# A change to a kernel

A Trainium2 kernel in raw Bass. Each change is traced through the code before it is run; then its result is given, and at the end why.

## The inputs

From the reference program:

~~~python
D_MODEL = 2048
BATCH = 1
SEQ = 256
DEPTH = 2
DEC_BATCH = 8
DEC_SEQ = 16
PAST_LEN = 128
CHUNK = 64
N_EVEN = (DEPTH + 1) // 2
N_ODD = DEPTH // 2
EPS = 1e-6
A_HEADS = 4
A_WIDTH = D_MODEL
A_HEAD_DIM = A_WIDTH // A_HEADS
GMLP_CHUNK = 128
B_HEADS = 8
B_DK = D_MODEL // B_HEADS
B_DV = D_MODEL // B_HEADS
B_WIDTH = B_HEADS * B_DV
ROPE_BASE = 10000.0
C_HEADS = 8
C_DK = D_MODEL // C_HEADS
C_DV = 2 * C_DK
C_WIDTH = C_HEADS * C_DV
GLA_RANK = 16
GLA_GATE_NORM = 16.0
GLA_BLOCK = 16
E_SPLITS = [A_WIDTH, A_WIDTH, A_WIDTH, B_HEADS * B_DK, B_HEADS * B_DK, B_WIDTH, B_WIDTH]
E_IN = sum(E_SPLITS)
E_MIX = A_WIDTH + B_WIDTH
O_SPLITS = [C_HEADS * C_DK, C_HEADS * C_DK, C_WIDTH, C_WIDTH, GLA_RANK]
O_IN = sum(O_SPLITS)
O_MIX = C_WIDTH
kernel_name = 'streaming_gmlp_retnet_gla_adaln'
_drawn_inputs = setup_inputs
def setup_inputs(seed: int = 0) -> dict:
    key = jax.random.key(seed)
    ks = jax.random.split(key, 24)
    f32 = jnp.float32
    nrm = lambda k, shape, s: jax.random.normal(k, shape, f32) * s
    return {
        'x_prompt': nrm(ks[0], (BATCH, SEQ, D_MODEL), 1.0),
        'x_sample': nrm(ks[1], (DEC_BATCH, DEC_SEQ, D_MODEL), 1.0),
        'state_ret': nrm(ks[2], (N_EVEN, DEC_BATCH, B_HEADS, B_DK, B_DV), B_DK ** -0.5),
        'state_gla': nrm(ks[3], (N_ODD, DEC_BATCH, C_HEADS, C_DK, C_DV), C_DK ** -0.5),
        'c_prompt': nrm(ks[4], (BATCH, D_MODEL), 1.0),
        'c_sample': nrm(ks[5], (DEC_BATCH, D_MODEL), 1.0),
        'norm_g': 1.0 + nrm(ks[6], (DEPTH, D_MODEL), 0.02),
        'w_mod': nrm(ks[7], (DEPTH, D_MODEL, 3 * D_MODEL), D_MODEL ** -0.5),
        'b_mod': nrm(ks[8], (DEPTH, 3 * D_MODEL), 0.02),
        'w_in_e': nrm(ks[9], (N_EVEN, D_MODEL, E_IN), D_MODEL ** -0.5),
        'gmlp_ln_g': 1.0 + nrm(ks[10], (N_EVEN, A_WIDTH), 0.02),
        'gmlp_ws': nrm(ks[11], (N_EVEN, A_HEADS, GMLP_CHUNK, GMLP_CHUNK), GMLP_CHUNK ** -0.5),
        'gmlp_bs': 1.0 + nrm(ks[12], (N_EVEN, A_HEADS, GMLP_CHUNK), 0.02),
        'ret_norm_g': 1.0 + nrm(ks[13], (N_EVEN, B_DV), 0.02),
        'w_out_e': nrm(ks[14], (N_EVEN, E_MIX, D_MODEL), E_MIX ** -0.5),
        'w_in_o': nrm(ks[15], (N_ODD, D_MODEL, O_IN), D_MODEL ** -0.5),
        'w_gk2': nrm(ks[16], (N_ODD, GLA_RANK, C_HEADS * C_DK), GLA_RANK ** -0.5),
        'b_gk': nrm(ks[17], (N_ODD, C_HEADS * C_DK), 0.02),
        'gla_norm_g': 1.0 + nrm(ks[18], (N_ODD, C_DV), 0.02),
        'w_out_o': nrm(ks[19], (N_ODD, O_MIX, D_MODEL), O_MIX ** -0.5),
        'final_g': 1.0 + nrm(ks[20], (D_MODEL,), 0.02),
    }
def setup_inputs(seed=0):
    import zlib
    import numpy as np
    out = dict(_drawn_inputs(seed))
    spreads = {}
    factors = {'gmlp_ln_g': 23.303,
     'gmlp_bs': 19.395,
     'ret_norm_g': 27.508,
     'b_gk': 4.852,
     'gla_norm_g': 100.645,
     'final_g': 23.025}
    for name, (base, spread) in spreads.items():
        noise = np.random.default_rng([zlib.crc32(name.encode()), seed]).standard_normal(out[name].shape)
        drawn = base * np.exp(spread * noise) if base else spread * noise
        out[name] = __import__('jax').numpy.asarray(drawn.astype(out[name].dtype))
    for name, factor in factors.items():
        out[name] = (out[name] * factor).astype(out[name].dtype)
    return out
~~~

## The kernel

This version passes the check below. Parts that the changes do not touch are left out, as marked.

~~~python
from contextlib import ExitStack
import numpy as np
import concourse.bass as bass
from concourse import mybir
from concourse.alu_op_type import AluOpType as ALU
F32 = mybir.dt.float32
F32R = mybir.dt.float32r
U8 = mybir.dt.uint8
ACT = mybir.ActivationFunctionType
P = 128
D = 2048
KT = D // P
NB = 8
LS = 16
NT = 3
NTOK = NT * P
SMP = 2 * P
W = 512
PAST = 128
A_HEADS, B_HEADS, C_HEADS = 4, 8, 8
DK = 256
DVB, DVC = 256, 512
KH = DK // P
RANK = 16
# ... lines 25 to 31 left out
NSLOT = 4
GK = 2
LEAD = 16
AHEAD = 3
# ... lines 36 to 46 left out
def build(nc, a, consts, outs):
# ... lines 48 to 56 left out
    with ExitStack() as ctx:
# ... lines 58 to 65 left out
        SC = bank("scores", [P, W])
        OB = [bank("mixed0", [P, W]), bank("mixed1", [P, W])]
# ... lines 68 to 70 left out
        hT = [sb("hT_hi", [P, KT, NTOK], F32R), sb("hT_lo", [P, KT, NTOK], F32R)]
# ... lines 72 to 96 left out
        hf = [carve(2560 + NTOK * i, NTOK) for i in range(2)]
        crow = carve(3584, D)
        cTf, cth = carve(10100, KT, NC9), carve(10244, KT, NC9)
        ws_nat, ws_diag = carve(512, A_HEADS, P), carve(1024, A_HEADS, P)
        wsT_all = carve(8704, A_HEADS, 2, P)
        bsT = carve(9728, 2, A_HEADS)
        va, ug, wz = carve(0, NT, W), carve(1536, NT, W), carve(3072, NT, W)
# ... lines 104 to 108 left out
        hc_all, hc = carve(1280, B_HEADS, 16), carve(1408, 16)
        ret_g = carve(1424, DVB)
        qkr = carve(1680, NT, W)
        qkT = carve(3216, 2 * KH, NTOK)
        swp = carve(4752, W)
        sTb = carve(5264, W)
        vb, wb = carve(5776, NT, DVB), carve(6544, NT, DVB)
        onb = carve(7312, NT, DVB)
# ... lines 117 to 120 left out
        smask = carve(C0 + 128, NTOK)
        gla_g = carve(C0 + 512, W)
        parity = carve(C0 + 1024, 2)
        lrT = carve(C0 + 1026, NTOK)
        wlr_raw, koc = carve(C0 + 1410, KT, RANK), carve(C0 + 1410, DK)
        gkw = carve(0, DK)
        eb, bend = carve(256, KH, NB), carve(272, KH)
        qkTc = carve(276, 2 * KH, NTOK)
        onc = carve(276, NT, W)
        bb = carve(1812, KH, NTOK)
        ktok = carve(1812, NT, DK)
        qd, kd = carve(2580, KH, NTOK), carve(3348, KH, NTOK)
        lev = [carve(4116, KH, 2 * P), carve(4628, KH, 2 * P)]
        pstc = carve(4116, KH, DVC)
        ee = carve(5140, KH, NTOK)
        vc = carve(5908, NT, W)
        wc = [carve(7444, W), carve(7956, W), carve(3348, W)]
        sTc = carve(8468, W)
        flat = [t[:, :, :].rearrange("p a b -> p (a b)")[:, 0:KT * RANK].rearrange("p (k c) -> p k c", k=KT) for t in yT]
# ... lines 140 to 146 stand in the diff
            ln_in wcur_done va_done va_out mix_full mix_done z_tanh y_done yb_full yb_hi yb_lo g_in x_added
            rt_const rot_done qkT_full qkT_done sc_full sT_done kd_done qm_done v_done o_full o_done
            pst_full pst_done pst_out up_full up_done
            gl_const lrw_in lrw_hi lrw_done lrT_full ones_done lrT_done gkw_in gk_full gk_ln
# ... lines 151 to 161 left out
        def acc_ready(eng, t, ai, r, j=3):
            if t < 2:
                eng.wait_ge(s["acc_full"], 2 * ai + t + 1)
            else:
                eng.wait_ge(s["w_used"], 4 * r + (j + 1 + LEAD))
        def turn_bank(q, wide):
            return (T[0], T[1], OB[0], OB[1])[q] if wide else T[q % 2]
# ... lines 169 to 225 left out
        def apart(eng):
            eng.sem_inc(s["passed"], 1)
# ... lines 228 to 233 left out
        def _(sp):
            def load(r, j, src):
# ... lines 236 to 238 left out
                for k in range(GK):
                    dst, part = raw[j][:, k, :], src[:, k]
                    if len(part.shape) == 3:
                        dst = dst.rearrange("p (s n) -> p s n", s=2)
                    sp.dma_start(dst, part).then_inc(raw_in[j], 16)
# ... lines 244 to 247 left out
            def start():
                sp.dma_start(crow[0:1, :], a["c_prompt"]).then_inc(s["c_in"], 16)
                sp.dma_start(crow[1:NC9, :], a["c_sample"]).then_inc(s["c_in"], 16)
# ... lines 251 to 270 left out
            def gmlp(h, hh, r, ai, before):
                for q, part in enumerate((1, 0)):
                    for g in range(2 * NSLOT):
                        k, rr, j = GK * g, r + (4 * q + g // 2), 2 * (g % 2)
# ... lines 275 to 293 left out
            def finish():
                for t in range(NT):
                    sp.wait_ge(s["final_done"], t + 1)
                    dst = y_s.rearrange("b l d -> (b l) d") if t == 2 else y_p[0, P * t:P * t + P, :]
                    sp.dma_start(dst, x[:, t, :]).then_inc(s["y_out"], 16)
                sp.wait_ge(s["y_out"], 16 * NT)
                sp.wait_ge(s["va_out"], 16 * A_HEADS)
                sp.wait_ge(s["pst_out"], 16 * (B_HEADS + C_HEADS))
                for i in range(NST):
                    sp.wait_ge(st_out[i], 16 * (B_HEADS + 2 * C_HEADS))
# ... lines 304 to 306 left out
        def _(pool):
            def start():
# ... lines 309 to 313 left out
                pool.affine_select(out=ident[:, :], in_=ident[:, :], compare_op=ALU.not_equal, fill=1.0, base=0,
                                   pattern=[[-1, P]], channel_multiplier=1).then_inc(s["ident_done"], 1)
                pool.dma_start(sel[:, :], consts["sel"]).then_inc(s["const_in"], 16)
                pool.memset(qmask[:, :, :, :], 0.0)
                pool.memset(ws_diag, 0.0).then_inc(s["ws_zero"], 1)
                pool.dma_start(x[:, 0:2, :], a["x_prompt"][0].rearrange("(t p) d -> p t d", p=P)).then_inc(s["x_in"], 16)
                pool.dma_start(x[:, 2, :], a["x_sample"].rearrange("b l d -> (b l) d")).then_inc(s["x_in"], 16)
                pool.dma_start(ws_nat, a["gmlp_ws"][0].rearrange("h t s -> t h s")).then_inc(s["ws_in"], 16)
                pool.wait_ge(s["ws_zero"], 1)
                for b in range(NB):
                    pool.dma_start(ws_diag[LS * b:LS * b + LS, :, LS * b:LS * b + LS],
                                   a["gmlp_ws"][0, :, 0:LS, 0:LS].rearrange("h t s -> t h s")).then_inc(s["ws_in"], 16)
                    pool.dma_start(bsT[LS * b:LS * b + LS, 1, :],
                                   a["gmlp_bs"][0, :, 0:LS].rearrange("h t -> t h")).then_inc(s["bs_in"], 16)
                pool.dma_start(bsT[:, 0, :], a["gmlp_bs"][0].rearrange("h t -> t h")).then_inc(s["bs_in"], 16)
            def rsqrt(n):
                pool.wait_ge(s["ms_done"], n)
                pool.tensor_tensor(rstd, ms, neg_half, ALU.pow).then_inc(s["rstd_done"], 1)
            def modulation(layer):
                if layer == 0:
# ... lines 334 to 340 stand in the diff
                    mod_rows(layer, mh, i)
                    for q in range(2):
                        for k in range(done, (4, 8, 12, 16)[2 * i + q]):
                            pool.wait_ge(s["hT_hi_done"], layer * KT + k + 1)
                            pool.tensor_tensor(hT[1][:, k, :], hf[k % 2], hT[0][:, k, :].bitcast(F32),
                                               ALU.subtract).then_inc(s["hT_done"], 1)
# ... lines 347 to 350 left out
            def mod_rows(layer, mh, i):
                for q in range(2):
                    at_least(pool, s["sel_full"], mh * 2 + (12 * layer + q - 1) + LEAD)
                    apart(pool)
                    pool.dma_start(modsb[q][BROW:BROW + 1, :], b_m[layer:layer + 1, bass.ds(mh * (2 * W) + q * W, W)])\
                        .then_inc(rows_in[q], 16)
# ... lines 357 to 363 stand in the diff
            def gmlp(h, hh, r, ai, before):
                mod_rows(1, h, hh)
                at_least(pool, s["va_done"], h * NT + LEAD)
                apart(pool)
                pool.dma_start(ln_g, a["gmlp_ln_g"][0, bass.ds(h * W, W)].partition_broadcast(P)).then_inc(s["ln_in"], 16)
                rsqrt(h + 2)
                pool.wait_ge(s["va_done"], h * NT + NT + LEAD)
# ... lines 371 to 377 stand in the diff
                    pool.wait_ge(gate_out[q], 32 * (layer + 1))
                pool.wait_ge(s["yb_full"], yi)
                if kind == "gl":
                    pool.wait_ge(s["pst_out"], kb * 4 + (16 * (B_HEADS + 2)))
# ... lines 382 to 392 left out
            def ret_setup():
                pool.wait_ge(s["x_added"], NT * O_RT + LEAD)
                for dst, src in ((cs, consts["cos"]), (sn, consts["sin"]), (mask01, consts["mask01"]),
                                 (hc_all, consts["hc"]), (ret_g, a["ret_norm_g"][0].partition_broadcast(P))):
                    pool.dma_start(dst, src).then_inc(s["rt_const"], 16)
                for dst, src in ((smask, consts["scan_mask"]), (parity, consts["parity"]),
                                 (gla_g, a["gla_norm_g"][0].partition_broadcast(P))):
                    pool.dma_start(dst, src).then_inc(s["gl_const"], 16)
                pool.dma_start(wlr_raw, w_o[:, :, 12288:12288 + RANK]).then_inc(s["lrw_in"], 16)
# ... lines 402 to 412 left out
                pool.dma_start(state[c % NST][:, :].rearrange("p (b v) -> p b v", b=n), piece(src, h, c))\
                    .then_inc(st_in[c % NST], 16)
            def st_store(piece, dst, h, c, sc, n):
                pool.wait_ge(s["up_done"], sc * 2 + 2)
# ... lines 417 to 423 stand in the diff
                    for kt in range(KH):
                        last = pool.tensor_copy(dst[:, kt], qv[:, kt])
                last.then_inc(s["qm_done"], 1)
            def ret(h, r, ai, oi, before):
                for c in range(CH_RT):
# ... lines 429 to 435 stand in the diff
                    .then_inc(s["pst_out"], 16)
                for c in range(CH_RT):
# ... lines 438 to 444 stand in the diff
                pool.memset(lrT[0:32, :], 1.0).then_inc(s["ones_done"], 1)
                gate_weights(0)
            def gate_weights(h):
                pool.dma_start(gkw[0:RANK, :], a["w_gk2"][0, :, bass.ds(h * DK, DK)]).then_inc(s["gkw_in"], 16)
                pool.dma_start(gkw[RANK:RANK + 1, :], a["b_gk"][:, bass.ds(h * DK, DK)]).then_inc(s["gkw_in"], 16)
            def gla(h, r, ai, oi, before):
                for c in range(NST):
# ... lines 452 to 458 stand in the diff
                    gate_weights(h + 1)
                pool.wait_ge(s["pst_done"], h * KH + (B_HEADS + KH))
                apart(pool)
                pool.dma_start(gla_p[0, 0, bass.ds(h, 1)].rearrange("o (k p) v -> p (o k) v", p=P), pstc)\
                    .then_inc(s["pst_out"], 16)
                for c in range(CH_GL):
                    st_store(gla_piece, gla_s[0], h, c, h * CH_GL + (N_RT + c), 2)
                    if 1 <= c <= NST:
                        pool.wait_ge(st_out[c - 1], h * 32 + 16 * (B_HEADS + 1))
                        apart(pool)
# ... lines 469 to 482 stand in the diff
        def _(act):
            def split(r, j):
                jj, rr = (j + AHEAD) % NSLOT, r + (j + AHEAD) // NSLOT
                act.wait_ge(raw_in[jj], 32 * rr + 32)
                at_least(act, s["w_used"], 4 * r + j + LEAD)
                act.activation(whi[jj][:, :, :], raw[jj][:, :, :], ACT.Copy).then_inc(s["hi_ready"], 1)
# ... lines 489 to 491 left out
            def start():
                lead(act, [s["modsb_done"]])
                act.wait_ge(s["cT_full"], 1)
                act.activation(cth, SC[:, 0:KT * NC9].rearrange("p (k c) -> p k c", k=KT), ACT.Tanh,
                               scale=0.5).then_inc(s["th_done"], 1)
                for j in range(AHEAD):
                    act.wait_ge(raw_in[j], 32)
                    act.activation(whi[j][:, :, :], raw[j][:, :, :], ACT.Copy).then_inc(s["hi_ready"], 1)
# ... lines 500 to 505 stand in the diff
                def gate_rows(mh, q):
                    act.wait_ge(s["sel_full"], mh * 2 + (12 * layer + q + 1) + LEAD)
                    at_least(act, gate_out[q], (mh - 4) * 16 + 32 * layer)
                    act.activation(gsb[q][0:NC9, :], OB[q][0:NC9, :], ACT.Copy).then_inc(s["sel_done"], 1)
                def pair(mh, gate, before):
                    for q in range(2):
                        last = (before, 1) if q == 0 else (mh, 0)
                        for g in range(2 * NSLOT):
# ... lines 514 to 521 left out
                            if layer == 0 and n in (10, 12):
                                act.wait_ge(s["wsT_full"], n // 2 - 4)
                                act.activation(wsT_all[:, :, n // 2 - 5, :],
                                               acc[:, 2, :].rearrange("p (h t) -> p h t", h=A_HEADS),
                                               ACT.Copy).then_inc(s["wsT_done"], 1)
# ... lines 527 to 532 left out
                def prompt_block(k):
                    if k < KT:
                        act.wait_ge(s["xT_full"], layer * KT + k + 1)
                        at_least(act, s["hT_done"], layer * KT + k - 1)
                        act.activation(hf[k % 2][:, 0:SMP], acc[:, k % 2, 0:SMP], ACT.Identity,
                                       scale=modT[:, KT + k, 0:1], bias=modT[:, k, 0:1]).then_inc(s["h_prompt"], 1)
                    if k:
                        act.wait_ge(s["h_done"], layer * KT + k)
                        act.activation(hT[0][:, k - 1, :], hf[(k - 1) % 2], ACT.Copy).then_inc(s["hT_hi_done"], 1)
# ... lines 542 to 546 left out
            def turned(before, q0, wide=False):
                kind, h, yi, yb = before
                for q in (q0, q0 + 1):
                    src = turn_bank(q, wide)[:, 0:NTOK].rearrange("p (o n) -> p o n", o=1)
                    act.wait_ge(s["yb_full"], yi + (q + 1))
                    act.activation(yT[0][:, bass.ds(yb + q, 1), :],
                                   src, ACT.Copy, scale=0.5).then_inc(s["yb_hi"], 1)
            def ret_state(before):
                act.wait_ge(s["pst_full"], before[1] + 1)
# ... lines 556 to 562 stand in the diff
                    if before and q == 0:
                        turned(before, 0)
                        turned(before, 2)
                        act.wait_ge(s["va_out"], before[1] * 16 + 16)
                    splits(rr + 2)
# ... lines 568 to 574 stand in the diff
                    act.activation(modsb[q][0:CROW, :], OB[q][0:CROW, :], ACT.Copy).then_inc(s["modsb_done"], 1)
                splits(r + 8)
                splits(r + 9)
                for t in range(NT):
                    acc_ready(act, t, ai + 2, r + 9)
                    act.activation(wz[:, t, :], acc[:, t, :], ACT.Tanh, scale=0.5).then_inc(s["z_tanh"], 1)
# ... lines 581 to 597 left out
            def ret(h, r, ai, oi, before):
# ... lines 599 to 611 left out
                for t in range(NT):
                    acc_ready(act, t, ai, r + 1)
                    act.activation(qkr[:, t, :], acc[:, t, :], ACT.Copy).then_inc(acc_out[t], 1)
                split(r + 2, 0)
                split(r + 2, 1)
                for t in range(NT):
# ... lines 618 to 620 left out
                    act.activation(qkT[:, :, P * t:P * t + P], T[t % 2][:, :].rearrange("p (q n) -> p q n", q=4),
                                   ACT.Copy).then_inc(s["qkT_done"], 1)
# ... lines 623 to 625 left out
                for t in range(NT):
                    acc_ready(act, t, ai + 1, r + 3)
                    if t == 0:
                        act.wait_ge(s["y_done"], h * NT + Z_RT + LEAD)
# ... lines 630 to 637 stand in the diff
                act.wait_ge(s["pst_out"], 16 * B_HEADS)
            def gla(h, r, ai, oi, before):
                split(r, 0)
                split(r, 1)
                for kt in range(KH):
                    act.wait_ge(s["gk_full"], h * KH + (kt + 1) + LEAD)
                    act.activation(ee[:, kt, :], OB[kt][:, 0:NTOK], ACT.Abs)
# ... lines 645 to 655 left out
                for t in range(NT):
                    acc_ready(act, t, ai, r + 1)
                    act.activation(vc[:, t, :], acc[:, t, :], ACT.Copy).then_inc(acc_out[t], 1)
                act.wait_ge(s["dif_done"], h * 2 + 1)
                act.wait_ge(s["x_added"], oi * NT + LEAD)
                for sign, dst in ((GATE, qd), (-GATE, kd)):
                    act.activation(dst[:, :, 0:SMP], ee[:, :, 0:SMP], ACT.Exp, scale=sign)
                    last = act.activation(dst[:, :, SMP:NTOK], bb[:, :, SMP:NTOK], ACT.Exp, scale=sign)
# ... lines 664 to 668 left out
                for kt in range(KH):
                    act.activation(ee[:, kt, 0:SMP], bb[:, kt, 0:SMP], ACT.Exp, scale=-GATE, bias=bend[:, kt:kt + 1])
                act.activation(ee[:, :, SMP:NTOK], ee[:, :, SMP:NTOK], ACT.Exp, scale=-GATE)
                act.activation(eb, bb[:, :, SMP:NTOK].rearrange("p k (b l) -> p k b l", l=LS)[:, :, :, LS - 1],
                               ACT.Exp, scale=GATE).then_inc(s["exp_done"], 1)
                for t in range(NT):
                    act.wait_ge(s["qkT_full"], h * NT + (B_HEADS * NT + t + 1))
                    v = T[t % 2][:, :].rearrange("p (q n) -> p q n", q=4)
                    act.activation(qkTc[:, 0:KH, P * t:P * t + P], v[:, 0:KH, :], ACT.Copy, scale=DK ** -0.5)
                    act.activation(qkTc[:, KH:2 * KH, P * t:P * t + P], v[:, KH:2 * KH, :], ACT.Copy)\
# ... lines 679 to 691 left out
                act.activation(koc, T[1][:, 0:DK], ACT.Copy, scale=parity[:, 1:2]).then_inc(s["kt_done"], 1)
                split(r + 3, 2)
                split(r + 3, 3)
                for t in range(NT):
                    acc_ready(act, t, ai + 1, r + 3)
                    act.activation(vc[:, t, :], acc[:, t, :], ACT.Copy).then_inc(acc_out[t], 1)
                split(r + 4, 0)
                for kt in range(KH):
                    act.wait_ge(s["pst_full"], h * KH + (B_HEADS + kt + 1))
                    act.activation(pstc[:, kt, :], T[kt][:, :], ACT.Copy).then_inc(s["pst_done"], 1)
# ... lines 702 to 704 left out
                for t in range(NT):
# ... lines 706 to 708 left out
                    act.activation(wc[t], acc[:, t, :], ACT.Tanh, scale=0.5).then_inc(s["z_tanh"], 1)
# ... lines 710 to 719 left out
        def _(dve):
            def split(r, j):
                jj, rr = (j + AHEAD) % NSLOT, r + (j + AHEAD) // NSLOT
                dve.wait_ge(s["hi_ready"], 4 * rr + (jj + 1))
                dve.tensor_tensor(wlo[jj][:, :, :], raw[jj][:, :, :], whi[jj][:, :, :].bitcast(F32),
                                  ALU.subtract).then_inc(s["lo_ready"], 1)
# ... lines 726 to 728 left out
            def start():
# ... lines 730 to 739 left out
                dve.scalar_tensor_tensor(out=cT[:, :, LOROW:LOROW + NC9], in0=cTf, scalar=0.5,
                                         in1=cT[:, :, 0:NC9].bitcast(F32), op0=ALU.mult,
                                         op1=ALU.subtract).then_inc(s["cT_done"], 1)
                for j in range(AHEAD):
                    dve.wait_ge(s["hi_ready"], j + 1)
                    dve.tensor_tensor(wlo[j][:, :, :], raw[j][:, :, :], whi[j][:, :, :].bitcast(F32),
                                      ALU.subtract).then_inc(s["lo_ready"], 1)
# ... lines 747 to 770 left out
            def modulation(layer):
                def layer_norm():
                    if layer == 0:
                        dve.wait_ge(s["ws_in"], 16 * (1 + NB))
                        dve.memset(ws_nat[0:64, :, 64:P], 0.0).then_inc(s["ws_masked"], 1)
                        dve.wait_ge(s["bs_in"], 16 * (1 + NB))
                        dve.drain()
                        norm(4, None, 0)
                    else:
# ... lines 780 to 785 stand in the diff
                    last.then_inc(s["diag_done"], 1)
                def selected(mh, q):
                    dve.wait_ge(s["sel_full"], mh * 2 + (12 * layer + q + 1) + LEAD)
                    dve.tensor_copy(modT[:, bass.ds(mh * 8 + 4 * q, 4), :],
                                    OB[q][:, 0:40].rearrange("p (c n) -> p c n", c=4)).then_inc(s["sel_done"], 1)
                def pair(mh, gate, before):
# ... lines 792 to 808 left out
                    if not gate:
                        dve.wait_ge(s["x_in"], 32)
# ... lines 811 to 813 left out
                def sample_block(k):
                    dve.wait_ge(s["h_prompt"], layer * KT + k + 1)
                    hs = hf[k % 2][:, SMP:NTOK].rearrange("p (b l) -> p b l", b=NB)
                    dve.tensor_tensor(hs, acc[:, k % 2, SMP:NTOK].rearrange("p (b l) -> p b l", b=NB),
# ... lines 818 to 821 left out
            def turned(before, q0, wide=False):
                kind, h, yi, yb = before
                for q in (q0, q0 + 1):
                    src = turn_bank(q, wide)[:, 0:NTOK].rearrange("p (o n) -> p o n", o=1)
                    dve.wait_ge(s["yb_hi"], yi + (q + 1))
                    dve.scalar_tensor_tensor(out=yT[1][:, bass.ds(yb + q, 1), :],
                                             in0=src, scalar=0.5,
                                             in1=yT[0][:, bass.ds(yb + q, 1), :].bitcast(F32),
                                             op0=ALU.mult, op1=ALU.subtract).then_inc(s["yb_lo"], 1)
            def silu(z0, th, z):
                for t in range(NT):
                    dve.wait_ge(s["z_tanh"], z0 + (t + 1))
                    dve.scalar_tensor_tensor(out=th(t), in0=th(t), scalar=1.0, in1=z(t),
                                             op0=ALU.add, op1=ALU.mult).then_inc(acc_out[t], 1)
            def mod_selected(mh, q):
                dve.wait_ge(s["sel_full"], mh * 2 + (12 + q + 1) + LEAD)
                dve.tensor_copy(modT[:, bass.ds(mh * 8 + 4 * q, 4), :],
                                SC[:, 40 * q:40 * q + 40].rearrange("p (c n) -> p c n", c=4)).then_inc(s["sel_done"], 1)
            def gmlp(h, hh, r, ai, before):
# ... lines 841 to 863 left out
                for t in range(NT):
                    dve.tensor_tensor(va[:, t, :], va[:, t, :], ln_g, ALU.mult).then_inc(s["va_done"], 1)
# ... lines 866 to 932 left out
            def ret(h, r, ai, oi, before):
# ... lines 934 to 947 left out
                for t in range(NT):
# ... lines 949 to 960 left out
                    dve.tensor_tensor(o[:, :, 0, :], o[:, :, 0, :], sv[:, :, 0, :], ALU.subtract)
# ... lines 962 to 973 left out
                for n, (c0, c1) in enumerate(((0, 256), (256, 384), (384, 512))):
                    last = dve.scalar_tensor_tensor(out=sTb[:, c0:c1], in0=SC[:, c0:c1],
                                                    scalar=hc[:, HC_PW + n:HC_PW + n + 1], in1=mask01[:, c0:c1],
                                                    op0=ALU.mult, op1=ALU.mult)
# ... lines 978 to 986 stand in the diff
            def level_diff(n):
                w = 64 << n
                v = lev[n % 2].rearrange("p k (n w) -> p k n w", w=w)
                b = bb[:, :, 0:SMP].rearrange("p k (n w) -> p k n w", w=w)
                for kt in range(KH):
                    last = dve.tensor_tensor(v[:, kt], b[:, kt],
                                             b[:, kt, :, w // 2 - 1:w // 2].to_broadcast([P, SMP // w, w]),
                                             ALU.subtract)
                return last
            def level_mult(n):
                w = 64 << n
                v = lev[n % 2].rearrange("p k (n w) -> p k n w", w=w)
                q = qkTc[:, 0:KH, 0:SMP].rearrange("p k (n w) -> p k n w", w=w)
                k = qkTc[:, KH:2 * KH, 0:SMP].rearrange("p k (n w) -> p k n w", w=w)
# ... lines 1001 to 1005 left out
            def gla(h, r, ai, oi, before):
# ... lines 1007 to 1015 left out
                for kt in range(KH):
                    dve.scalar_tensor_tensor(out=ee[:, kt, :], in0=OB[kt][:, 0:NTOK], scalar=0.0, in1=ee[:, kt, :],
                                             op0=ALU.min, op1=ALU.subtract).then_inc(s["gk_done"], 1)
# ... lines 1019 to 1022 left out
                dve.tensor_scalar(bend, bb[:, :, SMP - 1], GATE, None, ALU.mult)
                dve.wait_ge(s["pst_out"], h * 16 + 16 * B_HEADS)
                level_diff(0)
                level_diff(1)
                b32 = bb[:, :, 0:SMP].rearrange("p k (n w) -> p k n w", w=32)
                e32 = ee[:, :, 0:SMP].rearrange("p k (n w) -> p k n w", w=32)
                b16 = bb[:, :, SMP:NTOK].rearrange("p k (n w) -> p k n w", w=LS)
                e16 = ee[:, :, SMP:NTOK].rearrange("p k (n w) -> p k n w", w=LS)
# ... lines 1031 to 1039 left out
                dve.wait_ge(s["qkT_done"], h * NT + (B_HEADS + 1) * NT)
# ... lines 1041 to 1055 left out
                dve.wait_ge(s["sc_full"], h + (B_HEADS + 1))
                apart(dve)
                dve.copy_predicated(sTc, mask_u, SC[:, :]).then_inc(s["sT_done"], 1)
# ... lines 1059 to 1069 left out
                dve.wait_ge(s["o_full"], h * 2 + (2 * B_HEADS + 2))
# ... lines 1071 to 1086 left out
        def _(pe):
            def mm(out, lhsT, rhs, start=True, stop=True):
                return pe.matmul(out, lhsT, rhs, start=start, stop=stop, skip_group_check=True)
            def granule(r, j, lhs, k0, first, last, ai):
                pe.wait_ge(s["lo_ready"], 4 * r + (j + 1))
                for t in range(NT):
# ... lines 1093 to 1099 left out
                    if last and t < 2:
                        ins.then_inc(s["acc_full"], 1)
                ins.then_inc(s["w_used"], 1)
# ... lines 1103 to 1107 left out
            def start():
                lead(pe, [s["w_used"], s["sel_full"], s["mix_full"], s["gk_full"]])
                pe.wait_ge(s["ident_done"], 1)
                pe.wait_ge(s["c_in"], 32)
# ... lines 1112 to 1114 left out
                pe.wait_ge(s["const_in"], 16)
            def modulation(layer):
                pe.wait_ge(s["cT_done"], 1)
                def select(mh, q, gate):
# ... lines 1119 to 1126 left out
                    ins.then_inc(s["sel_full"], 1)
                def pair(mh, gate, before):
                    for q in range(2):
                        for g in range(2 * NSLOT):
                            r, j = mh * 4 + (R_MOD[layer] + 2 * q + g // NSLOT), g % NSLOT
                            pe.wait_ge(s["lo_ready"], 4 * r + (j + 1))
# ... lines 1133 to 1138 left out
                            ins.then_inc(s["w_used"], 1)
# ... lines 1140 to 1167 left out
            def turn_out(before, q0, wide=False):
                kind, h, yi, yb = before
                y, z0 = y_of[kind]
                if q0 and not wide:
                    pe.wait_ge(s["yb_lo"], yi + q0)
                if q0 == 0:
                    pe.wait_ge(s["y_done"], h * NT + (z0 + LEAD))
# ... lines 1175 to 1190 left out
            def gmlp(h, hh, r, ai, before):
                def both(q, steps):
                    for g in range(2 * NSLOT):
                        rr, j = r + (4 * q + g // 2), 2 * (g % 2)
# ... lines 1195 to 1197 left out
                        pe.wait_ge(s["lo_ready"], 4 * rr + (j + 2))
# ... lines 1199 to 1205 left out
                        ins.then_inc(s["w_used"], 1)
                        if g in steps:
                            steps[g]()
                def select(q):
# ... lines 1210 to 1214 left out
                    ins.then_inc(s["sel_full"], 1)
                both(0, end_steps(before, 2))
                both(1, {0: lambda: select(0)})
                def mix():
# ... lines 1219 to 1222 left out
                    for t in range(NT):
                        mm((OB[0], OB[1], SC)[t][:, :], wsT[:, t // 2, :], va[:, t, :]).then_inc(s["mix_full"], 1)
# ... lines 1225 to 1246 left out
            def ret_setup():
                pe.wait_ge(s["mix_done"], NT * A_HEADS + LEAD)
            def ret_prompt(before):
# ... lines 1250 to 1255 left out
                mm(OB[0][:, DVB:W], sTb[:, 2 * P:3 * P], vb[:, 1, :], False, True).then_inc(s["o_full"], 1)
# ... lines 1257 to 1264 left out
            def ret_piece(before, c):
# ... lines 1266 to 1274 left out
                for i in range(2):
# ... lines 1276 to 1280 left out
                    for e, k_tok in enumerate((qkr[:, 2, DK:2 * DK], kob)):
                        ins = mm(T[i][:, DVB * e:DVB * e + DVB], k_tok[g0:g0 + 32, P * kt:P * kt + P],
                                 vb[g0:g0 + 32, 2, :])
                    ins.then_inc(s["up_full"], 1)
            def ret(h, r, ai, oi, before):
# ... lines 1286 to 1302 left out
                def scores():
                    pe.wait_ge(s["qkT_done"], h * NT + NT)
                    at_least(pe, s["sT_done"], h + LEAD)
                    for k0, q0, n, c0 in ((0, 0, 256, 0), (128, 128, 128, 256), (256, 256, 128, 384)):
                        for kt in range(KH):
                            ins = mm(SC[:, c0:c0 + n], qkT[:, KH + kt, k0:k0 + P], qkT[:, kt, q0:q0 + n],
# ... lines 1309 to 1311 left out
            def gla_setup():
                pe.wait_ge(s["lrw_done"], 1)
                pe.wait_ge(s["o_done"], NT * B_HEADS + LEAD)
                for k in range(KT):
                    if k == KT // 2:
                        pe.wait_ge(s["hT_done"], 2 * KT)
                    for n, (hp, wp) in enumerate(((0, 0), (0, 1), (1, 0))):
                        ins = mm(OB[1][0:RANK, 0:NTOK], wlr[wp][:, k, :], hT[hp][:, k, :],
                                 k == 0 and n == 0, k == KT - 1 and n == 2)
                ins.then_inc(s["lrT_full"], 1)
                pe.wait_ge(s["lrT_done"], 1)
            def gla(h, r, ai, oi, before):
                def gates():
                    pe.wait_ge(s["gkw_in"], h * 32 + 32)
                    pe.wait_ge(s["o_done"], h * NT + B_HEADS * NT + LEAD)
                    for kt in range(KH):
                        mm(OB[kt][:, 0:NTOK], gkw[0:RANK + 1, P * kt:P * kt + P], lrT[0:RANK + 1, :])\
                            .then_inc(s["gk_full"], 1)
                project(r, ai, {1: gates, **end_steps(before, 2)})
                def turn(t):
                    pe.wait_ge(acc_out[t], ai + 1 + LEAD)
                    if t == 2:
                        pe.wait_ge(s["qkT_done"], h * NT + (B_HEADS * NT + 1))
# ... lines 1335 to 1340 left out
                def block_scores(key, query, k0, k1, q0, q1, c0):
                    row = k0 % P
                    for kt in range(KH):
                        ins = mm(SC[row:row + k1 - k0, c0:c0 + q1 - q0], key[:, kt, k0:k1], query[:, kt, q0:q1],
                                 kt == 0, kt == KH - 1)
                    return ins
                def diagonal():
                    pe.wait_ge(s["dec_done"], h * 5 + 1)
                    for t in range(2):
                        for i in range(4):
                            k0 = P * t + 32 * i
                            block_scores(kd, qd, k0, k0 + 32, k0, k0 + 32, 256 * t + 32 * i)
                    block_scores(kd, qd, SMP, NTOK, SMP, NTOK, 384)
                def level(n):
# ... lines 1355 to 1357 left out
                    for m in range(SMP // w):
# ... lines 1359 to 1363 left out
                def key_tails():
                    pe.wait_ge(s["dec_done"], h * 5 + 4)
                    pe.wait_ge(s["qkT_done"], h * NT + (B_HEADS + 1) * NT)
# ... lines 1367 to 1376 left out
                def prompt():
                    for t in range(NT):
                        pe.wait_ge(acc_out[t], ai + 2 + LEAD)
                    pe.wait_ge(s["sT_done"], h + (B_HEADS + 1) + LEAD)
# ... lines 1381 to 1383 left out
                    mm(OB[1][:, :], sTc[:, 2 * P:3 * P], vc[:, 1, :], False, True).then_inc(s["o_full"], 1)
# ... lines 1385 to 1390 left out
                    pe.wait_ge(s["qm_done"], h + (B_HEADS + 1))
                def piece(c):
                    kt, g0 = c // 4, 32 * (c % 4)
                    pe.wait_ge(st_in[c % NST], h * 32 + 16 * (B_HEADS + c // NST + 1))
# ... lines 1395 to 1399 left out
                    for i, k_tok in enumerate((ktok[:, 2, :], koc)):
                        if c:
                            pe.wait_ge(s["up_done"], h * (2 * CH_GL) + (2 * N_RT + 2 * c - 1 + i))
                        else:
                            pe.wait_ge(s["pst_done"], h * KH + (B_HEADS + 1 + i))
# ... lines 1405 to 1473 left out
~~~

## The check

Each version is built for the chip and then run in the instruction-level simulator with its race detector on. The run must end, and the outputs must be finite and agree with the reference within bounds. A version can fail by a data race, a semaphore race, a deadlock, NaN or inf, wrong values, a read of memory that it has not written, or a refusal by the build. The simulator fills memory that was never written with NaN and refuses most reads of bytes that still belong to an earlier tile.

## Change 1, to the kernel above

~~~diff
--- before.py
+++ after.py
@@ -140,7 +140,7 @@
         wlr = flat
         out_tmp = {"gm": carve(5120, NT, W), "rt": carve(3216, NT, W), "gl": carve(2580, NT, W)}
         out_g = {"gm": carve(6656, 2, W), "rt": carve(5776, 2, W), "gl": carve(4116, 2, W)}
-        names = """passed hi_ready lo_ready w_used acc_full const_in ws_in bs_in x_in c_in ident_done const_done
+        names = """passed hi_ready lo_ready w_used acc_full const_in ws_in bs_in x_in c_in ident_done
             cT_full th_done cT_done zero_done ws_zero ws_masked wsT_full wsT_done
             modsb_done sel_full sel_done ms_done rstd_done diag_done modT_done
             xT_full h_prompt h_done hT_hi_done hT_done
@@ -334,7 +334,7 @@
                     with pool.Fori(0, 2) as kind:
                         with pool.Fori(0, 2) as i:
                             mod_rows(0, kind * 2 + i, i)
-                rsqrt(1 if layer == 0 else N_NORM_1)
+                rsqrt(1 if layer == 0 else 2 + A_HEADS + B_HEADS)
                 done = 0
                 for i in range(2):
                     mh = 4 + i
@@ -357,7 +357,7 @@
                     pool.dma_start(modsb[q][GROW:GROW + 1, :],
                                    a["norm_g"][layer:layer + 1, bass.ds(i * (2 * W) + q * W, W)])\
                         .then_inc(rows_in[q], 16)
-            def products(ai, z0, y, gate_tile):
+            def products(ai, y, gate_tile):
                 for t in range(NT):
                     pool.wait_ge(acc_out[t], ai + LEAD)
                     pool.tensor_tensor(y[:, t, :], y[:, t, :], gate_tile(t), ALU.mult).then_inc(s["y_done"], 1)
@@ -371,7 +371,7 @@
                 apart(pool)
                 pool.dma_start(v_rows[:, bass.ds(h * W, W)], va[:, 2, :]).then_inc(s["va_out"], 16)
                 pool.wait_ge(s["mix_done"], h * NT + NT + LEAD)
-                products(ai + 3, h * NT, ug, lambda t: wz[:, t, :])
+                products(ai + 3, ug, lambda t: wz[:, t, :])
             def out(kind, pn, kb, r, ai, yi, oi, last, before):
                 layer = int(kind == "gl")
                 for q in range(2):
@@ -417,7 +417,7 @@
                 apart(pool)
                 pool.dma_start(piece(dst, h, c), state[c % NST][:, :].rearrange("p (b v) -> p b v", b=n))\
                     .then_inc(st_out[c % NST], 16)
-            def spread_q(q_samples, n):
+            def spread_q(q_samples):
                 for b2 in range(2):
                     qv = q_samples.rearrange("p k (b c l) -> p k b c l", c=2, l=LS)[:, :, :, b2, :]
                     dst = qmask[:, :, :, :].rearrange("p k (b c) l -> p k b c l", c=2)[:, :, :, b2, LS * b2:LS * b2 + LS]
@@ -429,7 +429,7 @@
                     st_load(ret_piece, st_r, h, c, 4)
                 pool.wait_ge(s["qkT_done"], h * NT + NT)
                 apart(pool)
-                spread_q(qkT[:, 0:KH, SMP:NTOK], h)
+                spread_q(qkT[:, 0:KH, SMP:NTOK])
                 pool.wait_ge(s["pst_done"], h + 1)
                 apart(pool)
                 pool.dma_start(ret_p[0, 0, bass.ds(h, 1)].rearrange("o (k p) v -> p (o k) v", p=P), pst)\
@@ -438,7 +438,7 @@
                     st_store(ret_piece, ret_s[0], h, c, h * CH_RT + c, 4)
                 rsqrt(h + (2 + A_HEADS))
                 pool.wait_ge(s["o_done"], h * NT + NT + LEAD)
-                products(ai + 2, 0, onb, lambda t: wb[:, t, :])
+                products(ai + 2, onb, lambda t: wb[:, t, :])
                 st_free(h + 1)
             def gla_setup():
                 pool.wait_ge(s["hT_done"], 2 * KT)
@@ -452,7 +452,7 @@
                     st_load(gla_piece, st_g, h, c, 2)
                 pool.wait_ge(s["dec_done"], h * 5 + 1)
                 apart(pool)
-                spread_q(qd[:, :, SMP:NTOK], h)
+                spread_q(qd[:, :, SMP:NTOK])
                 if not (isinstance(h, int) and h == C_HEADS - 1):
                     pool.wait_ge(s["gk_full"], h * KH + KH + LEAD)
                     apart(pool)
@@ -469,14 +469,13 @@
                         st_load(gla_piece, st_g, h, c - 1 + NST, 2)
                 rsqrt(h + (3 + A_HEADS + B_HEADS))
                 pool.wait_ge(s["o_done"], h * NT + (B_HEADS + 1) * NT + LEAD)
-                products(ai + 3, 0, onc, lambda t: wc[t])
+                products(ai + 3, onc, lambda t: wc[t])
                 st_free(h * 2 + (B_HEADS + 2))
             def finish():
                 pool.wait_ge(s["x_added"], NT * 32 + LEAD)
                 apart(pool)
                 pool.dma_start(work[:, 0:D], a["final_g"].partition_broadcast(P)).then_inc(s["fg_in"], 16)
                 rsqrt(4 + A_HEADS + B_HEADS + C_HEADS - 1)
-            N_NORM_1 = 2 + A_HEADS + B_HEADS
             walk(pool, dict(start=start, modulation=modulation, gmlp=gmlp, ret_setup=ret_setup, ret=ret,
                             gla_setup=gla_setup, gla=gla, out=out, finish=finish))
         @block.scalar
@@ -500,6 +499,8 @@
             def modulation(layer):
                 if layer:
                     act.wait_ge(s["x_added"], NT * O_GL + LEAD)
+                    act.wait_ge(s["lrw_in"], 16)
+                    act.activation(wlr[0], wlr_raw, ACT.Copy).then_inc(s["lrw_hi"], 1)
                 def panel_out(mh, q):
                     act.wait_ge(s["w_used"], mh * 16 + (4 * R_MOD[layer] + 8 * q + 8 + LEAD))
                     act.activation(modsb[q][0:CROW, :], T[q][0:CROW, :], ACT.Copy).then_inc(s["modsb_done"], 1)
@@ -556,7 +557,7 @@
                 act.activation(pst, T[1][:, :].rearrange("p (k v) -> p k v", k=KH), ACT.Copy)\
                    .then_inc(s["pst_done"], 1)
             def gmlp(h, hh, r, ai, before):
-                for q, (dst, a) in enumerate(((va, ai), (ug, ai + 1))):
+                for q, (dst, use) in enumerate(((va, ai), (ug, ai + 1))):
                     rr = r + 4 * q
                     splits(rr)
                     splits(rr + 1)
@@ -568,7 +569,7 @@
                     for j in range(3):
                         split(rr + 3, j)
                     for t in range(NT):
-                        acc_ready(act, t, a, rr + 3, 2)
+                        acc_ready(act, t, use, rr + 3, 2)
                         act.activation(dst[:, t, :], acc[:, t, :], ACT.Gelu_apprx_tanh).then_inc(acc_out[t], 1)
                     split(rr + 3, 3)
                     act.wait_ge(s["w_used"], 4 * rr + (16 + LEAD))
@@ -630,8 +631,6 @@
                     act.activation(vb[:, t, :], acc[:, t, 0:DVB], ACT.Copy).then_inc(s["v_done"], 1)
                     act.activation(wb[:, t, :], acc[:, t, DVB:W], ACT.Tanh, scale=0.5).then_inc(s["z_tanh"], 1)
             def gla_setup():
-                act.wait_ge(s["lrw_in"], 16)
-                act.activation(wlr[0], wlr_raw, ACT.Copy).then_inc(s["lrw_hi"], 1)
                 act.wait_ge(s["lrT_full"], 1)
                 act.wait_ge(s["ones_done"], 1)
                 act.activation(lrT[0:RANK, :], OB[1][0:RANK, 0:NTOK], ACT.Copy).then_inc(s["lrT_done"], 1)
@@ -780,6 +779,9 @@
                         dve.wait_ge(s["x_added"], NT * O_GL + LEAD)
                         x_stats(3)
                         norm(4, None, 1 + A_HEADS + B_HEADS)
+                        dve.wait_ge(s["lrw_hi"], 1)
+                        dve.tensor_tensor(wlr[1], wlr_raw, wlr[0].bitcast(F32), ALU.subtract)\
+                           .then_inc(s["lrw_done"], 1)
                     dve.wait_ge(s["ident_done"], 1)
                     for t in range(NT):
                         last = dve.tensor_scalar(diag[:, t, :], ident[:, :], rstd[:, t:t + 1], None, ALU.mult)
@@ -978,9 +980,8 @@
                 last.then_inc(s["sT_done"], 1)
                 silu(h * NT + Z_RT, lambda t: wb[:, t, :], lambda t: acc[:, t, DVB:W])
             def gla_setup():
-                dve.wait_ge(s["lrw_hi"], 1)
-                dve.tensor_tensor(wlr[1], wlr_raw, wlr[0].bitcast(F32), ALU.subtract).then_inc(s["lrw_done"], 1)
                 dve.drain()
+                dve.wait_ge(s["sel_full"], 24 + LEAD)
                 dve.memset(sTc, 0.0)
                 dve.wait_ge(s["gl_const"], 48)
                 dve.wait_ge(s["pst_out"], 16 * B_HEADS)
~~~

### Trace

1. Hunks in order.
- The name `const_done` leaves the semaphore list.
- Pool `modulation`: `N_NORM_1` becomes `2 + A_HEADS + B_HEADS`.
- `products` loses `z0`.
- Pool `gmlp`, `ret` and `gla` call `products` without it.
- `spread_q` loses `n`, and its two calls follow.
- The definition of `N_NORM_1` goes.
- ACT `modulation(1)` gains the `lrw_in` wait and the copy `wlr_raw` -> `wlr[0]`, incrementing `lrw_hi`.
- ACT `gmlp`: loop variable `a` becomes `use`, twice.
- ACT `gla_setup` loses that wait and copy.
- DVE `layer_norm` for layer 1 gains the `lrw_hi` wait and the subtract into `wlr[1]`, incrementing `lrw_done`.
- DVE `gla_setup` loses them and gains a wait for `sel_full` at `24 + LEAD` before `memset(sTc)`.

2. Names and arguments. Do any old uses remain? `const_done` appears in no printed line; `start` waits on `const_in`. Whether an omitted line names it cannot be told. The body of `products` never reads `z0`, and the printed part of `spread_q` never reads `n`. All three `products` calls and both `spread_q` calls have matching arity. `2 + 4 + 8 = 14` is the old value of `N_NORM_1`. In ACT `gmlp`, `acc_ready(act, t, use, rr + 3, 2)` receives the same number as before. These are renamings only.

3. Source of the moved copy. Is `wlr_raw` filled before ACT reads it in `modulation(1)`? Pool `ret_setup` issues `pool.dma_start(wlr_raw, ...)` with `.then_inc(s["lrw_in"], 16)`, before any retention head. ACT waits for 16, the complete count of one DMA. The Trainium skill's DMA page makes the full 16 the point at which the data has landed. Could modulation overwrite it? The range starts at `C0 + 1410`; `hf` ends at 2560 + 768 = 3328, `crow` and `cTf` are first-layer inputs, and `C0` is left out. `koc`, the printed alias, is written inside `gla`, after the projection. No printed write falls between load and copy.

4. Destination. `wlr = flat` views the first 256 columns of each `yT`. Is the last retention output still reading `yT`? ACT first executes `act.wait_ge(s["x_added"], NT * O_GL + LEAD)`, and DVE has the same wait. That count follows the output product that consumes `yT`. The next printed writer of `yT` is `turned`, reached in layer 1 only after the low-rank projection. The early write has room.

5. Could the two new waits form a cycle? ACT increments `lrw_hi` right after `x_added` and `lrw_in`. DVE waits for 1 after `norm(4, None, 13)`, and nothing in the ACT prefix needs DVE's diagonal. So `lrw_hi` reaches 1 and `lrw_done` reaches 1. `sel_full` for layer 1 tops out at `mh*2 + 12 + q + 1` with mh = 5, q = 1, which is 24, plus LEAD. PE issues that select within `modulation(1)`, so DVE's new wait is met. No deadlock appears. Operands are legal too: DVE takes two SBUF tensors that start at partition 0, dtype views unchanged.

6. What did the removed waits order besides `wlr`? In the old code ACT incremented `lrw_hi` in its `gla_setup`, after all of its `modulation(1)` work; DVE then incremented `lrw_done`, and PE `gla_setup` began with `pe.wait_ge(s["lrw_done"], 1)`. That wait therefore placed PE after every ACT instruction of `modulation(1)`. Now it is met near the start of that modulation, so PE's accesses in `gla_setup` need other edges: the `hT` reads and the `OB[1]` write.

7. `hT` reads. For k = 0..7 PE reads `hT` before its wait for `hT_done` at `2 * KT`. Are those blocks written? Pool's loop with i = 0 runs `done` up to 8, waiting on `hT_hi_done` for each block. Only then, with i = 1, does Pool call `mod_rows(1, 5, 1)`, whose row DMAs feed `rows_in`. The selects for mh = 5 need those rows, though PE's wait on `rows_in` stands in omitted lines. Acc bank reuse also ties PE's later transposes to earlier blocks. For k = 8 the wait at 32 covers blocks 8..15, first and last alike. This read is plausibly ordered.

8. `OB[1]` write. The first matmul is `mm(OB[1][0:RANK, 0:NTOK], wlr[0][:, 0, :], hT[0][:, 0, :], True, False)`, issued at k = 0. Who used that bank last? The layer-1 select for mh = 5, q = 1 writes `OB[1]` and raises `sel_full` to 24 + LEAD. ACT `gate_rows(5, 1)` then waits for exactly that value and runs `act.activation(gsb[q][0:NC9, :], OB[q][0:NC9, :], ACT.Copy).then_inc(s["sel_done"], 1)`. This reads partitions 0..8 of `OB[1]`, columns 0..511. The matmul writes partitions 0..15, columns 0..383: same bank, same quadrant, overlapping bytes.

9. Does any printed wait put the read first? PE `gla_setup` waits up to its last matmul are `lrw_done` >= 1, now early; `o_done` >= `NT * B_HEADS + LEAD`, met by retention before the modulation; and `hT_done`, only at k = 8, after 24 matmuls have already targeted the bank. None names `sel_done`. Does PE's own order help? It orders the select before the new matmuls, but ACT's read starts only on the completion of that select. So PE proceeds while ACT is released.

10. Could the tail of PE `modulation` supply the edge? Lines 1140 to 1167 are left out, so a final `sel_done` wait there is not excluded. A reuse wait inside `select` would concern the previous contents of the bank, and the last select has no successor within the modulation. On the printed lines the old closing edge was `lrw_done`, and it has moved ahead of the read.

11. DVE `memset(sTc)`. Columns 8468..8979 may alias modulation operands; the old `lrw_hi` wait ordered it after ACT's last gate copy. The new `sel_full` wait orders it after PE's last select, hence after PE's reads and the ACT panel copies feeding it. ACT's final `gsb` write is not covered, but the placement of `gsb` is in left-out lines. The later `gk_full` waits follow `lrT_done`, so the rest of `gla` remains behind ACT's `gla_setup`.

12. Weighing. Names, counts, `wlr` storage and the progress of the waits close. The strongest fault is PE writing `OB[1]` while ACT copies the last gate rows from it. The Trainium skill's PSUM page states that a TensorE write beside a ScalarE read in one bank and quadrant is a collision that hardware does not arbitrate. Wrong gate rows could follow, but the race detector would meet the unordered pair first. The doubt is an unseen `sel_done` wait at the end of PE's modulation. The forecast is a data race.

Verdict before the run: it fails with a data race (chance of passing: 36 in 100).

### Result

The version failed with a data race.

~~~text
PsumBankConflict: PSUM bank conflict (core 0): PE WRITE(mixed1) and the earlier Activation READ(mixed1) both use PSUM bank 7, partitions 0-31, and nothing orders them: the earlier instruction is Activation instruction #754 and engine PE is only synchronized with Activation instructions through #752.
Prior Instruction I-6856 : ACT Activation wait:S[gate_out1]>=48 out=[dt.float32@work_set+2048:[[10646, 9], [1, 512]]] in=[dt.float32@mixed1_set:[[512, 9], [1, 512]], 0, 1, 0] func=ActivationFunctionType.Copy  update:S[sel_done]++1
Current Instruction I-14911 :  PE Matmult wait:S[o_done]>=40 out=[dt.float32@mixed1_set:[[512, 16], [1, 384]]] in=[dt.float32r@hT_hi_set:[[6144, 128], [1, 384]], dt.float32r@yT_hi_set:[[3072, 128], [1, 16]]] start_tensor_calc=True stop_tensor_calc=False tile_size=(128, 32) tile_position=(0, 0) 
~~~

## Trying a fix

Steps 8 to 10 found this fault. The `Activation READ(mixed1)` of nine rows is the last gate copy; its wait `gate_out1>=48` is `(5 - 4) * 16 + 32`. The `PE WRITE(mixed1)` of 16 by 384, with `o_done>=40` = 24 + LEAD, is the first low-rank matmul. The hoisted `lrw_done` set it off; a repair can order PE after that copy. `gate_out[1]` at 64, which Pool already awaits, can do so.

~~~diff
--- before.py
+++ after.py
@@ -1314,7 +1314,7 @@
                 pe.wait_ge(s["lrw_done"], 1)
                 pe.wait_ge(s["o_done"], NT * B_HEADS + LEAD)
+                pe.wait_ge(gate_out[1], 64)
+                pe.wait_ge(s["hT_done"], 2 * KT)
                 for k in range(KT):
-                    if k == KT // 2:
-                        pe.wait_ge(s["hT_done"], 2 * KT)
                     for n, (hp, wp) in enumerate(((0, 0), (0, 1), (1, 0))):
                         ins = mm(OB[1][0:RANK, 0:NTOK], wlr[wp][:, k, :], hT[hp][:, k, :],
~~~

The last store of `gsb[1]` likely waits for the gate copy, in a left-out line, so its full count orders PE behind the bank read. Moving the `hT_done` wait to the front also covers the first eight blocks, which the old `lrw_done` protected through ACT. The risk is a deadlock, should the left-out issuer of that store need later PE work, or another hidden edge of the old wait, such as an alias under `sTc`. A pass is more likely. Chance of passing: 80 in 100.

The patched version passed the check.

The run confirms that the race is gone; the patched version was not run on a chip. The patch adds more order than the bank needs: PE also awaits the `gsb[1]` store, whose issue stands in left-out lines, so that edge was partly a guess. The matmuls on the first eight blocks of `hT` can no longer start before `hT_done` reaches 32, which gives up that overlap. No run tested either wait alone. The early split of `wlr` is kept.

## Why change 1 failed

In the passing kernel ACT raised `lrw_hi` in `gla_setup`, behind the gate copy on its FIFO queue, and DVE then raised `lrw_done`. That chain kept PE away from `OB[1]`.

The deciding rule is in the Trainium skill's PSUM page: a TensorE write and a ScalarE read in one bank and quadrant at the same time collide, and hardware does not arbitrate. By that page, an overlap on trn2 raises a `PSUM_COLLISION` error and the read mostly gets wrong data, here wrong gate rows (this version was not run on a chip).

The trace in hindsight. The forecast was right, for the real cause. Steps 6, 8 and 9 decided it: the moved `lrw_done` edge, the shared bank with its two shapes, and the absence of any printed `sel_done` wait. The values 24 for `sel_full` and 24 matmuls before `hT_done` recount correctly.

Step 10 rested on left-out lines; the message settles that no closing wait there ordered PE after the copy. Step 7 also leaned on omitted PE waits; the patched version puts both new waits before those `hT` reads, so its pass does not test that step. Step 11 left the place of `gsb` open: the message puts this copy at `work_set+2048`, clear of `sTc` whether that counts bytes or elements. The new wait before `memset(sTc)` is unchanged in the patched version.

To carry over. When a semaphore increment is moved earlier on its engine, list every access that its old place put before the waiter, PSUM banks included, and check that each one that conflicts with what the waiter does next is still ordered before it by some other edge; the buffer named by the semaphore may be safe while an unrelated bank is not.
